# A change to a kernel

A Trainium2 kernel in Tile. Each change is traced through the code before it is run; then its result is given, and at the end why.

## The inputs

From the reference program:

~~~python
D_MODEL = 1024
BATCH = 1
SEQ = 512
DEPTH = 1
NORM_EPS = 1e-6
CHUNK = 128
N_BRANCHES = 2
GMLP_WIDTH = D_MODEL
GMLP_GROUPS = 8
GMLP_GROUP_DIM = GMLP_WIDTH // GMLP_GROUPS
SSM_EXPAND = 2
D_INNER = SSM_EXPAND * D_MODEL
HEAD_DIM = 64
N_SSM_HEADS = D_INNER // HEAD_DIM
N_SSM_GROUPS = 8
HEADS_PER_GROUP = N_SSM_HEADS // N_SSM_GROUPS
D_STATE = 128
CONV_WIDTH = 4
CONV_DIM = D_INNER + 2 * N_SSM_GROUPS * D_STATE
SSM_NORM_GROUP = D_INNER // N_SSM_GROUPS
D_FF = 4 * D_MODEL
IN_PROJ_DIM = 2 * GMLP_WIDTH + D_INNER + CONV_DIM + N_SSM_HEADS + N_BRANCHES * D_MODEL
_SPLITS = tuple(np.cumsum([2 * GMLP_WIDTH, D_INNER, CONV_DIM, N_SSM_HEADS]).tolist())
kernel_name = "hybrid_gmlp_ssd_gated_block"
_first_inputs = setup_inputs
_narrow_inputs = setup_inputs
~~~

The reference program's inputs, by name, type and shape:

~~~text
x: float32 [1, 512, 1024]
norm_mix_g: float32 [1, 1024]
w_in: float32 [1, 1024, 10272]
conv_w: float32 [1, 4, 1, 4096]
conv_b: float32 [1, 4096]
dt_bias: float32 [1, 32]
a_log: float32 [1, 32]
d_skip: float32 [1, 32]
ssm_norm_g: float32 [1, 2048]
v_norm_g: float32 [1, 1024]
v_norm_b: float32 [1, 1024]
w_spatial: float32 [1, 8, 128, 128]
b_spatial: float32 [1, 8, 128]
b_gates: float32 [1, 2048]
w_proj_a: float32 [1, 1024, 1024]
w_proj_b: float32 [1, 2048, 1024]
w_out: float32 [1, 1024, 1024]
norm_mlp_g: float32 [1, 1024]
w_mlp_up: float32 [1, 1024, 4096]
w_mlp_down: float32 [1, 4096, 1024]
norm_final_g: float32 [1024]
~~~

## The kernel

This version passes the check below.

~~~python
import collections
import heapq
from contextlib import ExitStack
import numpy as np
import concourse.bass as bass
import concourse.tile as tile
from concourse import mybir
from concourse._compat import with_exitstack
F32 = mybir.dt.float32
F32R = mybir.dt.float32r
AF = mybir.ActivationFunctionType
ALU = mybir.AluOpType
PSUM = bass.MemoryType.PSUM
DRAM = bass.MemoryType.DRAM
P = 128
T = 512
NT = T // P
DM = 1024
KD = DM // P
NH = 32
NG = 8
R = NH // NG
HD = 64
DFF = 4096
NQ = 4
EPS = 1e-6
SD, SA, SI, SS, SB, SC = 9, (12, 20), 8, 7, 9, 9
H2D = 0, 1.5, 2.5, 5.5, .4, 2.2, .6, 6, 8.5, 8.5
NR = 4
FIRST = {5: (9, 8), 6: (10, 9)}
ON_DVE = 3, 5
AHEAD = {(4, 0): (7, 1), (4, 1): (9, 2), (2, 0): (10, 5), (2, 1): (11, 6)}
HALVES, B12 = (0, 2, 1, 3), 6
HPAD = 16, 32, 32, 32, 32, 32, 32, 48
WARM = 2, 0
PV_CONVW, PV_CONVB, PV_BG, PV_SSMG = 0, 128, 160, 176
PV_N = 192
SL = 1024
VW = 352
NV = 12
@with_exitstack
def block_kernel(ctx: ExitStack, tc: tile.TileContext, x, w_v, w_all, w_up, wspt, pvec, hvec, g_mix, g_mlp, g_fin, v_g, v_b,
                 b_sp, out):
    nc = tc.nc
    def pool(name, bufs=1, **kw):
        return tc.tile_pool(name=name, bufs=bufs, reuse_waits="tile", **kw)
    const = ctx.enter_context(pool("const"))
    wpool = ctx.enter_context(pool("wpool"))
    ps = ctx.enter_context(pool("ps", space=PSUM))
    dram = ctx.enter_context(pool("dram", space=DRAM))
    small = ctx.enter_context(pool("small"))
    dtp = ctx.enter_context(pool("dtp"))
    big = ctx.enter_context(pool("big"))
    def acc_tile():
        return ps.tile([P, T], F32, tag="acc", name="acc", bufs=4)
    def sm_tile():
        return ps.tile([P, T], F32, tag="sm", name="sm", bufs=4)
    class Slabs:
        def __init__(self):
            self.ready, self.raws, self.loaded = [], [], 0
            self.todo = collections.deque()
            self.early = False
        def load(self):
            raw = wpool.tile([P, SL], F32, tag="wraw", name="wraw", bufs=2)
            if self.loaded < NV:
                raw = raw[:, :2 * VW]
                nc.sync.dma_start(raw, w_v[self.loaded])
            else:
                nc.sync.dma_start(raw, w_all[self.loaded - NV])
            self.raws.append(raw)
            self.loaded += 1
        def slab(self):
            if not self.raws:
                self.load()
            r = parts_of(self.raws.pop(0))
            while self.early and len(self.raws) < 2 and self.loaded < NV + w_all.shape[0] - 8 * NQ:
                self.load()
            return r
        def make(self):
            if self.todo:
                self.ready.append(self.todo.popleft()())
        def ahead(self, n):
            while len(self.ready) < n and self.todo:
                self.make()
        def take(self, ahead=2):
            if not self.ready:
                self.make()
            s = self.ready.pop(0)
            self.ahead(ahead)
            return s
    def parts_of(raw, pair=None):
        n = raw.shape[-1]
        hi, lo = pair or (wpool.tile([P, SL], F32R, tag=n_, name=n_, bufs=4)[:, :n] for n_ in ("whi", "wlo"))
        nc.scalar.copy(hi, raw)
        nc.vector.tensor_sub(lo, raw, hi.bitcast(F32))
        return hi, lo
    slabs = Slabs()
    slabs.todo.extend([slabs.slab] * (NV + w_all.shape[0] - 8 * NQ))
    class Weave:
        def __init__(self):
            self.now, self.due, self.seq = 0.0, [], 0
        def at(self, delay, fn):
            heapq.heappush(self.due, (self.now + delay, self.seq, fn))
            self.seq += 1
        def step(self, d=1.0):
            self.now += d
            while self.due and self.due[0][0] <= self.now:
                heapq.heappop(self.due)[2]()
        def flush(self):
            while self.due:
                heapq.heappop(self.due)[2]()
    wv = Weave()
    def mm3(o, st, mv, first, last, d=1.0):
        nc.tensor.matmul(o, st[0], mv[1], start=first, stop=False)
        nc.tensor.matmul(o, st[1], mv[0], start=False, stop=False)
        nc.tensor.matmul(o, st[0], mv[0], start=False, stop=last)
        wv.step(d)
    def trio(o, st, mv, first, last, d=0.5):
        for i, (a, b) in enumerate(((0, 1), (1, 0), (0, 0))):
            nc.tensor.matmul(o, st[a], mv[b], start=first and i == 0, stop=last and i == 2, skip_group_check=True)
        wv.step(d)
    def cut(pair, *idx):
        return tuple(a[(slice(None),) + idx] for a in pair)
    def wk(w, k, n=P):
        return cut(w, slice(k * n, (k + 1) * n))
    def tsl(t):
        return slice(t * P, (t + 1) * P)
    def tok_major(actT, evac, order="slabs", n=T, halve_last=False, ahead=2):
        accs = [acc_tile()[:, :n] for _ in range(NT)]
        def unit(t, kk, w):
            for j in range(2):
                k = 2 * kk + j
                mm3(accs[t], cut(actT, k, tsl(t)), wk(w, j, n), k == 0, k == KD - 1, n / T)
        if order == "slabs":
            for kk in range(4):
                w = slabs.take()
                for t in range(NT):
                    unit(t, kk, w)
                    if kk == 3:
                        evac(t, accs[t])
        else:
            ws = [slabs.take(0)]
            last = [accs[-1][:, 0:256], sm_tile()[:, 0:256]] if halve_last else []
            def half(hf, kk):
                for j in range(2):
                    k = 2 * kk + j
                    w = cut(ws[kk], slice(j * T + hf * 256, j * T + (hf + 1) * 256))
                    mm3(last[hf], cut(actT, k, tsl(NT - 1)), w, k == 0, k == KD - 1, 0.5)
            slabs.ahead(2)
            for t in range(NT - len(last) // 2):
                unit(t, 0, ws[0])
            for hf in range(len(last)):
                half(hf, 0)
            ws += [slabs.take(0) for _ in range(3)]
            slabs.ahead(1)
            for t in range(NT - len(last) // 2):
                for kk in (1, 2, 3):
                    unit(t, kk, ws[kk])
                    if ahead > 2 and t == NT - 1 and kk == 1:
                        slabs.ahead(2)
                evac(t, accs[t])
            for hf in range(len(last)):
                for kk in (1, 2, 3):
                    half(hf, kk)
                evac(NT - 1, last[hf], hf)
    def chan_major(actT, evac, n=1, ahead=2):
        for i in range(n):
            w = slabs.take(ahead)
            acc = acc_tile()
            for k in range(KD):
                mm3(acc, wk(w, k), cut(actT, k), k == 0, k == KD - 1)
            evac(i, acc)
    pv = const.tile([P, PV_N], F32, name="pv")
    hv = const.tile([P, 96], F32, name="hv")
    def rms_scale(ss):
        ms = small.tile([P, 1], F32, tag="rms_ms", name="rms_ms", bufs=4)
        nc.vector.tensor_scalar(ms, ss, 1.0 / DM, EPS, ALU.mult, ALU.add)
        rs = small.tile([P, 1], F32, tag="rms_rs", name="rms_rs", bufs=4)
        nc.gpsimd.tensor_tensor(rs, ms, mhalf, ALU.pow)
        return rs
    def rms_norm(xt, gs, work):
        h = work.tile([P, DM], F32, tag="rms_h", name="rms_h", bufs=2)
        ss = small.tile([P, 1], F32, tag="rms_ss", name="rms_ss", bufs=4)
        nc.scalar.activation(h, xt, AF.Square, accum_out=ss)
        rs = rms_scale(ss)
        for b in range(2):
            hb = slice(b * T, (b + 1) * T)
            nc.vector.scalar_tensor_tensor(h[:, hb], xt[:, hb], rs, gs[b], ALU.mult, ALU.mult)
        return h
    def half_T(h, t, b, actT):
        pt = sm_tile()
        for j in range(4):
            nc.tensor.transpose(pt[:, tsl(j)], h[:, tsl(4 * b + j)], ident)
        ptv = pt.rearrange("p (j q) -> p j q", j=4)
        hi, lo = cut(actT, slice(4 * b, 4 * b + 4), tsl(t))
        nc.scalar.copy(hi, ptv)
        nc.vector.tensor_sub(lo, ptv, hi.bitcast(F32))
    def to_T(h, t, actT):
        for b in range(2):
            half_T(h, t, b, actT)
    ht_cm = pool("htp")
    htp = ht_cm.__enter__()
    hT = tuple(htp.tile([P, KD, T], F32R, name=n) for n in ("hTh", "hTl"))
    mA = big.tile([P, KD, T], F32, tag="big", name="mA")
    NC = NT * NH
    dt, ddt, ecs, cdec, ncs = (dtp.tile([P, NT, NH], F32, name=n) for n in ("dt", "ddt", "ecs", "cdec", "ncs"))
    csd = dram.tile([NT, NH, P], F32, name="csd")
    def flat(a):
        return a.rearrange("p t h -> p (t h)")
    ya_cm = pool("ya")
    yap = ya_cm.__enter__()
    yA = tuple(yap.tile([P, KD, T], F32R, name=n) for n in ("yah", "yal"))
    gm_cm = pool("gm")
    gm = gm_cm.__enter__()
    v = gm.tile([P, NT, DM], F32, name="v")
    ph0_cm = pool("ph0")
    ph0 = ph0_cm.__enter__()
    grow = ph0.tile([1, DM], F32, name="grow")
    xts = [ph0.tile([P, DM], F32, tag="xt", name="xt", bufs=4) for _ in range(NT)]
    halves = [slice(0, T), slice(T, DM)]
    with tc.manual_schedule():
        nc.scalar.dma_start(grow, g_mix[None, :])
        def load_x(t, parts=1):
            for b in range(parts):
                hb = slice(b * DM // parts, (b + 1) * DM // parts)
                nc.sync.dma_start(xts[t][:, hb], x[t * P:(t + 1) * P, hb])
        raws = [wpool.tile([P, SL], F32, tag="wraw", name="wraw", bufs=2) for _ in range(2)]
        vh = [slice(0, VW), slice(VW, 2 * VW)]
        load_x(0, 2)
        load_x(1)
        for i in range(2):
            for b in range(2):
                nc.sync.dma_start(raws[i][:, vh[b]], w_v[i, :, vh[b]])
        load_x(2)
        load_x(3)
        nc.sync.dma_start(hv, hvec.partition_broadcast(P))
        slabs.loaded = 2
        for _ in range(2):
            slabs.todo.popleft()
        ones = const.tile([P, P], F32, name="ones")
        nc.gpsimd.memset(ones, 1.0)
        ident = const.tile([P, P], F32, name="ident")
        nc.gpsimd.affine_select(ident, ones, pattern=[[-1, P]], base=0, channel_multiplier=1,
                                compare_op=ALU.is_equal, fill=0.0)
        mhalf = small.tile([P, 16], F32, name="mhalf")[:, 0:1]
        nc.gpsimd.memset(mhalf, -0.5)
        triu = const.tile([P, P], F32, name="triu")
        nc.gpsimd.affine_select(triu, ones, pattern=[[1, P]], base=0, channel_multiplier=-1,
                                compare_op=ALU.is_ge, fill=0.0)
        warm = acc_tile()
        def keep_warm(n):
            for _ in range(n):
                nc.tensor.matmul(warm[:, :P], ident, ident, start=True, stop=True)
        keep_warm(WARM[0])
        gps = []
        for b in range(2):
            gp = sm_tile()
            nc.tensor.matmul(gp, ones[0:1, :], grow[:, halves[b]], start=True, stop=True)
            gps.append(gp)
        keep_warm(WARM[1])
        hs, rs = [], []
        sq = ph0.tile([P, DM], F32, tag="rms_sq", name="rms_sq", bufs=1)
        parts = [tuple(wpool.tile([P, SL], F32R, tag=n, name=n, bufs=4) for n in ("whi", "wlo")) for _ in range(2)]
        def square(t, n=1):
            ss = [small.tile([P, 1], F32, tag="rms_ss", name="rms_ss", bufs=4) for _ in range(n)]
            for b in range(n):
                hb = slice(b * DM // n, (b + 1) * DM // n)
                nc.scalar.activation(sq[:, hb], xts[t][:, hb], AF.Square, accum_out=ss[b])
            if n == 2:
                nc.vector.tensor_add(ss[0], ss[0], ss[1])
            rs.append(rms_scale(ss[0]))
        def gain(t):
            h = ph0.tile([P, DM], F32, tag="rms_h", name="rms_h", bufs=2)
            for b in range(2):
                nc.vector.scalar_tensor_tensor(h[:, halves[b]], xts[t][:, halves[b]], rs[t], gps[b], ALU.mult, ALU.mult)
            hs.append(h)
        def part(i, b, eng):
            if eng is None:
                nc.scalar.copy(parts[i][0][:, b], raws[i][:, b])
            else:
                eng.tensor_sub(parts[i][1][:, b], raws[i][:, b], parts[i][0][:, b].bitcast(F32))
        accs = [acc_tile()[:, :VW] for _ in range(NT)]
        def vstep(t, k):
            w = cut(parts[k // 2], vh[k % 2])
            st = cut(hT, k, tsl(t))
            for i, (a, b) in enumerate(((0, 0), (1, 0), (0, 1))):
                nc.tensor.matmul(accs[t], st[a], w[b], start=k == 0 and i == 0, stop=False)
            wv.step(VW / T)
        def hi_part(i, b):
            part(i, vh[b], None)
        def lo_part(i, b, eng):
            part(i, vh[b], eng)
        square(0, 2)
        gain(0)
        square(1)
        hi_part(0, 0)
        half_T(hs[0], 0, 0, hT)
        lo_part(0, 0, nc.gpsimd)
        hi_part(0, 1)
        half_T(hs[0], 0, 1, hT)
        lo_part(0, 1, nc.gpsimd)
        vstep(0, 0)
        vstep(0, 1)
        gain(1)
        for b in range(2):
            hi_part(1, b)
        lo_part(1, 0, nc.vector)
        lo_part(1, 1, nc.gpsimd)
        square(2)
        to_T(hs[1], 1, hT)
        vstep(0, 2)
        vstep(0, 3)
        gain(2)
        square(3)
        for k in range(2):
            vstep(1, k)
        to_T(hs[2], 2, hT)
        for k in range(2, 4):
            vstep(1, k)
        gain(3)
        for k in range(2):
            vstep(2, k)
        to_T(hs[3], 3, hT)
        for k in range(2, 4):
            vstep(2, k)
        slabs.make()
        slabs.make()
        for k in range(4):
            vstep(3, k)
    ph0_cm.__exit__(None, None, None)
    nc.sync.dma_start(pv, pvec)
    dtw_cm = pool("dtw")
    dtw = dtw_cm.__enter__()
    xr = dtw.tile([P, NT, NH], F32, name="dt_x")
    da = dtw.tile([P, NT, NH], F32, name="dt_da")
    cs = dtw.tile([P, NT, NH], F32, name="cs")
    for kk in (2, 3):
        w = slabs.take()
        for t in range(NT):
            for j in range(2):
                k = 2 * kk + j
                mm3(accs[t], cut(hT, k, tsl(t)), wk(w, j, VW), k == 0, k == KD - 1, VW / T)
            if kk == 3:
                nc.scalar.activation(v[:, t, 0:VW - NH], accs[t][:, NH:VW], AF.Gelu)
                nc.vector.tensor_add(xr[:, t, :], accs[t][:, 0:NH], hv[:, 0:NH])
    def dt_side():
        def softplus():
            xf = flat(xr)
            ax, e, d, u, u2, q = (dtw.tile([P, NC], F32, name=f"dt_{i}") for i in range(6))
            nc.vector.scalar_tensor_tensor(ax, xf, -1.0, xf, ALU.mult, ALU.max)
            nc.scalar.activation(e, ax, AF.Exp, scale=-1.0)
            aexp = dtw.tile([P, NH], F32, name="dt_a")
            nc.scalar.activation(aexp, hv[:, 32:64], AF.Exp)
            nc.vector.tensor_scalar_add(d, e, 2.0)
            nc.vector.reciprocal(d, d)
            nc.vector.tensor_mul(u, e, d)
            nc.vector.tensor_mul(u2, u, u)
            nc.vector.tensor_scalar_mul(q, u2, 1.0 / 15.0)
            for m in (13, 11, 9, 7, 5, 3):
                nc.vector.scalar_tensor_tensor(q, q, 1.0 / m, u2, ALU.add, ALU.mult)
            nc.vector.scalar_tensor_tensor(q, q, 1.0, u, ALU.add, ALU.mult)
            nc.vector.tensor_scalar_max(xf, xf, 0.0)
            nc.vector.scalar_tensor_tensor(flat(dt), q, 2.0, xf, ALU.mult, ALU.add)
            nc.vector.tensor_tensor(da, dt, aexp[:, None, :].broadcast_to([P, NT, NH]), ALU.mult)
            nc.vector.tensor_scalar_mul(flat(da), flat(da), -1.0)
        def cumulate():
            cps = sm_tile()
            nc.tensor.matmul(cps[:, 0:NC], triu, flat(da), start=True, stop=True)
            nc.tensor.matmul(cps[:, NC:2 * NC], ones, flat(da), start=True, stop=True)
            nc.vector.tensor_copy(flat(cs), cps[:, 0:NC])
            nc.vector.tensor_scalar_mul(flat(ncs), flat(cs), -1.0)
            nc.scalar.activation(flat(ecs), cps[:, 0:NC], AF.Exp)
            nc.scalar.activation(flat(cdec), cps[:, NC:2 * NC], AF.Exp)
            nc.vector.tensor_sub(flat(ddt), cps[:, NC:2 * NC], flat(cs))
            nc.scalar.activation(flat(ddt), flat(ddt), AF.Exp)
            nc.vector.tensor_mul(flat(ddt), flat(ddt), flat(dt))
        def store():
            tps = sm_tile()
            nc.tensor.transpose(tps[:, 0:P], flat(cs), ident)
            csT = dtw.tile([P, P], F32, name="csT")
            nc.vector.tensor_copy(csT, tps[:, 0:P])
            nc.sync.dma_start(csd.rearrange("t h l -> (t h) l"), csT)
        softplus()
        wv.at(20, cumulate)
        wv.at(28, store)
    dt_side()
    gm2_cm = pool("gm2")
    gm2 = gm2_cm.__enter__()
    wsp = gm2.tile([P, NG, P], F32, name="wsp")
    nc.sync.dma_start(wsp, wspt)
    nc.gpsimd.tensor_tensor(wsp, wsp, triu[:, None, :].broadcast_to([P, NG, P]), ALU.mult)
    bsp = gm2.tile([P, NG, P], F32, name="bsp")
    nc.sync.dma_start(bsp, b_sp.partition_broadcast(P))
    vgb = gm2.tile([P, DM], F32, name="vgb")
    nc.sync.dma_start(vgb, v_g.partition_broadcast(P))
    vbb = gm2.tile([P, DM], F32, name="vbb")
    nc.sync.dma_start(vbb, v_b.partition_broadcast(P))
    def v_evac(t, acc):
        nc.scalar.activation(v[:, t, DM - VW:DM], acc, AF.Gelu)
        st = small.tile([P, 2, 6], F32, tag="bnst", name="bnst", bufs=2)
        for i in range(2):
            nc.vector.bn_stats(st[:, i, :], v[:, t, i * T:(i + 1) * T])
        mv = small.tile([P, 2], F32, tag="bnmv", name="bnmv", bufs=2)
        nc.vector.bn_aggr(mv, st.rearrange("p a b -> p (a b)"))
        rs = small.tile([P, 1], F32, tag="bnrs", name="bnrs", bufs=2)
        nc.vector.tensor_scalar_add(mv[:, 1:2], mv[:, 1:2], EPS)
        nc.gpsimd.tensor_tensor(rs, mv[:, 1:2], mhalf, ALU.pow)
        nc.vector.scalar_tensor_tensor(v[:, t, :], v[:, t, :], mv[:, 0:1], vgb, ALU.subtract, ALU.mult)
        nc.vector.scalar_tensor_tensor(v[:, t, :], v[:, t, :], rs, vbb, ALU.mult, ALU.add)
    def v_mid(t, acc):
        nc.scalar.activation(v[:, t, VW - NH:2 * VW - NH], acc, AF.Gelu)
    tok_major(hT, v_mid, n=VW)
    tok_major(hT, v_evac, n=VW)
    def ga_evac(n, acc):
        nc.scalar.activation(mA[:, n, :], acc, AF.Sigmoid, bias=pv[:, PV_BG + n:PV_BG + n + 1])
    chan_major(hT, ga_evac, KD)
    wv.flush()
    for g in range(NG):
        s = gm.tile([P, NT, P], F32, tag="s", name="s", bufs=2)
        def mix(g=g, s=s):
            sp = sm_tile()
            for t in range(NT):
                nc.tensor.matmul(sp[:, tsl(t)], v[:, t, tsl(g)], wsp[:, g, :], start=True, stop=True)
            nc.vector.tensor_tensor(s, sp.rearrange("p (t q) -> p t q", t=NT),
                                    bsp[:, g:g + 1, :].broadcast_to([P, NT, P]), ALU.add)
        def u_evac(_, acc, g=g, s=s):
            u = gm.tile([P, T], F32, tag="u", name="u", bufs=2)
            nc.scalar.activation(u, acc, AF.Gelu)
            sf = s.rearrange("p t q -> p (t q)")
            nc.vector.tensor_mul(sf, sf, u)
            nc.scalar.copy(yA[0][:, g, :], sf)
            nc.vector.tensor_sub(yA[1][:, g, :], sf, yA[0][:, g, :].bitcast(F32))
        wv.at(2, mix)
        chan_major(hT, u_evac)
    gm2_cm.__exit__(None, None, None)
    dtw_cm.__exit__(None, None, None)
    gm_cm.__exit__(None, None, None)
    def pa_evac(n, acc):
        nc.vector.tensor_mul(mA[:, n, :], acc, mA[:, n, :])
    chan_major(yA, pa_evac, KD)
    ya_cm.__exit__(None, None, None)
    ybp_cm = pool("ybp")
    ybp = ybp_cm.__enter__()
    yB = tuple(ybp.tile([P, KD, T], F32R, name=n) for n in ("yBh", "yBl"))
    pB = ybp.tile([P, KD, T], F32, name="pB")
    sd_cm = pool("ssd")
    sd = sd_cm.__enter__()
    zcur = {}
    def z_pair(gp):
        def z_evac(t, acc):
            zs = sd.tile([P, T], F32, tag="zs", name="zs", bufs=NT)
            nc.scalar.activation(zs, acc, AF.Silu)
            zcur[t] = gp, zs
        tok_major(hT, z_evac)
    def xbc(g):
        xc = sd.tile([P, 4, T], F32, tag="xc", name="xc", bufs=2)
        def conv(i, acc):
            ct = (2 * g, 2 * g + 1, 16 + g, 24 + g)[i]
            cw = pv[:, PV_CONVW + 4 * ct:PV_CONVW + 4 * ct + 4]
            cv = sd.tile([P, T], F32, tag="cv", name="cv", bufs=2)
            nc.scalar.activation(cv, acc, AF.Identity, scale=cw[:, 3:4], bias=pv[:, PV_CONVB + ct:PV_CONVB + ct + 1])
            for s_ in (1, 2, 3):
                nc.vector.scalar_tensor_tensor(cv[:, s_:], acc[:, :T - s_], cw[:, 3 - s_:4 - s_], cv[:, s_:],
                                               ALU.mult, ALU.add)
            nc.scalar.activation(xc[:, i, :], cv, AF.Silu)
        chan_major(hT, conv, 4)
        return xc
    def ssd(g, xc, last_delay=None):
        h0, h1 = R * g, R * (g + 1)
        st = {}
        def bc(a, c):
            return a[:, c, h0:h1].unsqueeze(2).broadcast_to([P, R, HD])
        def r4(a):
            return a.rearrange("p (r d) -> p r d", r=R)
        def two(a, n, tag, bufs, on_dve=False):
            hi, lo = (sd.tile([P, n], F32R, tag=tag + x_, name=tag + x_, bufs=bufs) for x_ in "hl")
            if on_dve:
                nc.vector.tensor_copy(hi, a)
            else:
                nc.scalar.copy(hi, a)
            nc.vector.tensor_sub(lo, a, hi.bitcast(F32))
            return hi, lo
        def mm3s(o, a, b):
            nc.tensor.matmul(o, a[0], b[1], start=True, stop=False)
            nc.tensor.matmul(o, a[1], b[0], start=False, stop=False)
            nc.tensor.matmul(o, a[0], b[0], start=False, stop=True)
        def decay(hf):
            lm = sd.tile([P, 2, R, P], F32, tag="lm", name="lm", bufs=2)
            for j in range(2):
                nc.sync.dma_start(lm[:, j], csd[2 * hf + j, h0:h1, :].partition_broadcast(P))
            lmf = lm.rearrange("p j r q -> p (j r q)")
            for j in range(2):
                for r in range(R):
                    nc.vector.tensor_scalar(lm[:, j, r, :], lm[:, j, r, :], ncs[:, 2 * hf + j, h0 + r:h0 + r + 1], None,
                                            ALU.add)
                st["lm", 2 * hf + j] = lm[:, j]
            nc.gpsimd.affine_select(lm, lm, pattern=[[0, 2], [0, R], [1, P]], base=0, channel_multiplier=-1,
                                    compare_op=ALU.is_ge, fill=-1e30)
            nc.scalar.activation(lmf, lmf, AF.Exp)
        def stage_a(c):
            if c == 0:
                st["cT"] = two(xc[:, 3, :], T, "cT", 1)
                st["yg"] = sd.tile([P, NT, 256], F32, tag="yg", name="yg", bufs=1)
                st["ss"] = small.tile([P, NT], F32, tag="yss", name="yss", bufs=2)
            cl = tsl(c)
            sx = sm_tile()
            nc.tensor.matmul(sx[:, 3 * P:4 * P], xc[:, 2, cl], xc[:, 3, cl], start=True, stop=True)
            for i in range(3):
                nc.tensor.transpose(sx[:, tsl(i)], xc[:, i, cl], ident)
            lm = st["lm", c]
            xb = sd.tile([P, 256], F32, tag="xb", name="xb", bufs=2)
            nc.scalar.copy(xb, sx[:, 0:256])
            xb4 = r4(xb)
            nc.vector.tensor_tensor(lm, lm, sx[:, None, 3 * P:4 * P].broadcast_to([P, R, P]), ALU.mult)
            if c < NT - 1:
                bT = two(sx[:, 2 * P:3 * P], P, "bT", 2)
            xdt = sd.tile([P, R, HD], F32, tag="xdt", name="xdt", bufs=2)
            nc.gpsimd.tensor_tensor(xdt, xb4, bc(dt, c), ALU.mult)
            if c < NT - 1:
                xdd = sd.tile([P, 256], F32, tag="xdd", name="xdd", bufs=1)
                nc.gpsimd.tensor_tensor(r4(xdd), xb4, bc(ddt, c), ALU.mult)
                st["s", c] = bT, two(xdd, 256, "xdd2", 2, True)
            xD = sd.tile([P, 256], F32, tag="xD", name="xD", bufs=2)
            nc.gpsimd.tensor_tensor(r4(xD), xb4, hv[:, 64 + h0:64 + h1].unsqueeze(2).broadcast_to([P, R, HD]), ALU.mult)
            st[c] = lm, xdt, xD
        def stage_s(c):
            hs = st.get("hs")
            stp = sm_tile()
            mm3s(stp[:, 0:256], *st["s", c])
            hn = sd.tile([P, 256], F32, tag="hs", name="hs", bufs=2)
            if c == 0:
                nc.vector.tensor_copy(hn, stp[:, 0:256])
            else:
                nc.vector.tensor_tensor(r4(hn), r4(hs), bc(cdec, c), ALU.mult)
                nc.vector.tensor_add(hn, hn, stp[:, 0:256])
            st["hs"] = hn
            st["h2", c] = two(hn, 256, "hs2", 2)
        def stage_b(c):
            lm, xdt, xD = st.pop(c)
            yp = sm_tile()
            if c > 0:
                mm3s(yp[:, 256:512], cut(st["cT"], tsl(c)), st["h2", c - 1])
            for r in range(R):
                nc.tensor.matmul(yp[:, r * HD:(r + 1) * HD], lm[:, r, :], xdt[:, r, :], start=True, stop=True)
            yv = st["yg"][:, c, :]
            if c > 0:
                nc.vector.tensor_tensor(r4(yv), r4(yp[:, 256:512]), bc(ecs, c), ALU.mult)
                nc.gpsimd.tensor_tensor(xD, xD, yv, ALU.add)
            nc.vector.tensor_add(yv, yp[:, 0:256], xD)
            gp, zs = zcur[c]
            assert gp == g // 2
            nc.vector.tensor_mul(yv, yv, zs[:, (g % 2) * 256:(g % 2) * 256 + 256])
            nc.scalar.activation(xD, yv, AF.Square, accum_out=st["ss"][:, c:c + 1])
            ms = st["ss"][:, c:c + 1]
            rs = small.tile([P, 1], F32, tag="yrs", name="yrs", bufs=4)
            nc.vector.tensor_scalar(ms, ms, 1.0 / 256, EPS, ALU.mult, ALU.add)
            nc.gpsimd.tensor_tensor(rs, ms, mhalf, ALU.pow)
            nc.vector.tensor_scalar_mul(yv, yv, rs)
        def stage_c(j):
            tp = sm_tile()
            for c in range(NT):
                nc.tensor.transpose(tp[:, tsl(c)], st["yg"][:, c, tsl(j)], ident)
            i = 2 * g + j
            sg = pv[:, PV_SSMG + i:PV_SSMG + i + 1]
            hi, lo = cut(yB, i % KD)
            nc.scalar.activation(hi, tp, AF.Copy, scale=sg)
            nc.vector.scalar_tensor_tensor(lo, tp, sg, hi.bitcast(F32), ALU.mult, ALU.subtract)
        sa = SA[g % 2]
        for hf in range(2):
            wv.at(sa - SD + 2 * SI * hf, lambda hf=hf: decay(hf))
        for c in range(NT):
            wv.at(sa + SI * c, lambda c=c: stage_a(c))
            if c < NT - 1:
                wv.at(sa + SI * c + SS, lambda c=c: stage_s(c))
            wv.at(sa + SI * c + SB, lambda c=c: stage_b(c))
        for j in range(2):
            wv.at(last_delay or sa + SI * 3 + SB + SC + j, lambda j=j: stage_c(j))
    def pb1_evac(n, acc):
        nc.scalar.copy(pB[:, n, :], acc)
    for g in range(NG):
        xc = xbc(g)
        if g % 2 == 0:
            z_pair(g // 2)
        ssd(g, xc, last_delay=KD * KD + 2 if g == 4 else None)
        if g == 4:
            chan_major(yB, pb1_evac, KD)
    def gb_evac(n, acc):
        sg = sd.tile([P, T], F32, tag="cv", name="sgb", bufs=2)
        nc.scalar.activation(sg, acc, AF.Sigmoid, bias=pv[:, PV_BG + KD + n:PV_BG + KD + n + 1])
        nc.vector.tensor_mul(pB[:, n, :], pB[:, n, :], sg)
        nc.vector.tensor_add(mA[:, n, :], mA[:, n, :], pB[:, n, :])
        nc.vector.tensor_copy(pB[:, n, :], sg)
    chan_major(hT, gb_evac, KD)
    wv.flush()
    sd_cm.__exit__(None, None, None)
    nr_cm = pool("n2r", side="right")
    nr = nr_cm.__enter__()
    nr.tile([P, 24], F32, name="nr_pad")
    mg_cm = pool("mg", side="right")
    mg = mg_cm.__enter__()
    mg_t = tuple(mg.tile([P, KD, T], F32R, name=n) for n in ("mh", "ml"))
    def pb2_evac(n, acc):
        m = mg.tile([P, T], F32, tag="m", name="m", bufs=2)
        nc.vector.tensor_mul(m, acc, pB[:, n, :])
        nc.vector.tensor_add(m, m, mA[:, n, :])
        hi, lo = cut(mg_t, n)
        nc.scalar.copy(hi, m)
        nc.vector.tensor_sub(lo, m, hi.bitcast(F32))
    chan_major(yB, pb2_evac, KD)
    x1 = big.tile([P, NT, DM], F32, tag="big", name="x1")
    for t in range(NT):
        nc.sync.dma_start(x1[:, t, :], x[t * P:(t + 1) * P, :])
    def res_evac(nh):
        def evac(t, acc):
            xs = x1[:, t, nh * T:(nh + 1) * T]
            nc.vector.tensor_add(xs, acc, xs)
        return evac
    ybp_cm.__exit__(None, None, None)
    ht_cm.__exit__(None, None, None)
    tok_major(mg_t, res_evac(0))
    n2 = ctx.enter_context(pool("n2"))
    gbc = nr.tile([P, DM], F32, name="gbc2")
    nc.sync.dma_start(gbc, g_mlp.partition_broadcast(P))
    h2 = nr.tile([P, KD, T], F32, name="h2")
    hq = {}
    for k in range(1, 8):
        n2.tile([P, HPAD[k - 1]], F32, name=f"hq_pad{k}")
        hq[k] = tuple(n2.tile([P, 4, 256], F32R, name=f"hq{k}{x_}") for x_ in "hl")
    n2.tile([P, HPAD[7]], F32, name="hq_pad8")
    b11, b12, b21, b22 = (h2[:, 4 * j:4 * j + 4, 256 * l:256 * l + 256] for j in range(2) for l in range(2))
    def quad(k, a):
        nc.scalar.copy(hq[k][0], a)
        nc.vector.tensor_sub(hq[k][1], a, hq[k][0].bitcast(F32))
    def h2_b12():
        quad(B12, b12)
        quad(3, b22)
    def h2_t1():
        nc.vector.tensor_sub(b12, b11, b12)
        quad(5, b12)
    def h2_t234():
        nc.vector.tensor_add(b22, b22, b12)
        nc.vector.tensor_sub(b11, b11, b22)
        nc.vector.tensor_sub(b21, b21, b22)
    def h2_tile(h, t):
        for b in range(2):
            pt = sm_tile()
            for j in range(4):
                nc.tensor.transpose(pt[:, tsl(j)], h[:, tsl(4 * b + j)], ident)
            nc.scalar.copy(h2[:, 4 * b:4 * b + 4, tsl(t)], pt.rearrange("p (j q) -> p j q", j=4))
    steps = {}
    def n2_evac(t, acc):
        res_evac(1)(t, acc)
        xt, h = x1[:, t, :], nr.tile([P, DM], F32, tag="rms_h", name="rms_h", bufs=1)
        ss = small.tile([P, 1], F32, tag="rms_ss", name="rms_ss", bufs=4)
        rs = []
        def square():
            nc.scalar.activation(hq[3][0].rearrange("p k t -> p (k t)"), xt, AF.Square, accum_out=ss)
        def gain():
            for b in range(2):
                hb = slice(b * T, (b + 1) * T)
                nc.vector.scalar_tensor_tensor(h[:, hb], xt[:, hb], rs[0], gbc[:, hb], ALU.mult, ALU.mult)
        def scale():
            rs.append(rms_scale(ss))
        steps[t] = square, scale, gain, lambda: h2_tile(h, t)
        for i in range(3 if t < 2 else 0):
            wv.at(H2D[i], steps[t][i])
        if t < 2:
            wv.at(H2D[3], steps[t][3])
        elif t == 2:
            wv.at(H2D[4], lambda: quad(5, b11))
            wv.at(H2D[4] + 8, lambda: [nc.scalar.activation(a, b.bitcast(F32), AF.Copy, scale=-1.0) for a, b in zip(hq[1], hq[5])])
            wv.at(H2D[5], square)
        else:
            quad(2, b21)
            square()
            for f in (steps[2][1], steps[2][2], scale):
                f()
            for d, f in zip(H2D[6:], (gain, steps[2][3], steps[3][3], h2_b12)):
                wv.at(d, f)
    rp = ctx.enter_context(pool("utiles"))
    tiles = [rp.tile([P, SL], F32, name=f"ut{i}") for i in range(7)]
    later = [(0, 1), (0, 2), (0, 5), (0, 6), (0, 3), (0, 7), (1, 1), (0, 4), (1, 2), (1, 5), (1, 6), (1, 3), (1, 7)]
    items = []
    for qd in range(NQ):
        if qd == 0:
            items += [("c", 0)] + [("p", 1, k) for k in (1, 2)] + [("c", 1)] + [("p", 1, k) for k in (6, 5, 7, 3, 4)]
        else:
            items += [("p", 2 * qd + u, k) for u, k in later]
        items += [("s", qd, 1, c) for c in range(2)] + [("p", 2 * qd + 1, 4)] * (qd > 0)
        items += [("s", qd, k, c) for k in (5, 6, 2, 7, 3, 4) for c in range(2)]
    place = {it: j for j, it in enumerate(items)}
    sums_at, need = collections.defaultdict(list), []
    for u in range(2, 2 * NQ):
        j = place["p", u, 5]
        dve = u in ON_DVE
        ds = dict(zip((1, 3, 2, 4), ((7, 6, 4, 2) if dve else (8, 7, 5, 3)) if u % 2 else (8, 7, 4, 2)))
        for n in (1, 3, 2, 4):
            sums_at[j - ds[n]].append((u, n, dve or (u % 2 == 0 and n == 4)))
        s1, m = j - ds[1], lambda k: place["p", u, k] - 3
        need += [(s1, 0, (u, None), None if dve else 2), (s1 if dve else j - ds[3], 1, (u, 2), 2),
                 (min(m(1), j - ds[3]), 2, (u, 0), 0), (min(m(2), j - ds[4]), 3, (u, 1), 1), (s1 if dve else m(4), 4, (u, 3), 3)]
    for n, d in ((1, 0), (3, 0), (2, 0), (4, 3)):
        sums_at[d].append((1, n, n == 4))
    DB = w_all.shape[0] - 8 * NQ
    for qd in range(NQ):
        for c in range(2):
            at = lambda k: place["s", qd, k, c]
            ds = {1: at(5) - 8, 2: at(6) - 6, 3: at(7) - 8, 4: at(3) - 6}
            made = lambda k: place["p", 2 * qd, 1] + AHEAD[k, c][0] if qd == NQ - 1 and (k, c) in AHEAD else at(k) - 3
            for n in ds:
                sums_at[ds[n]].append(((qd, c), n, False))
            need += [(ds[1], 5, ((qd, c), None), 2), (made(1), 6, ((qd, c), 0), 0), (made(2), 7, ((qd, c), 1), 1),
                     (ds[3], 8, ((qd, c), 2), 2), (made(4), 9, ((qd, c), 3), 3)]
    need.sort(key=lambda n: n[:2])
    def source(u, i):
        return w_up[4 * u + i] if isinstance(u, int) else w_all[DB + 8 * u[0] + 2 * i + u[1]]
    class Quarters:
        def __init__(self):
            self.free, self.at = list(tiles), {}
            self.todo = [((0, i), i) for i in HALVES] + [((1, i), i) for i in range(4)] + [((1, None), 2)]
            self.todo += [n[2:] for n in need]
        def pump(self):
            while self.free and self.todo:
                t = self.free.pop(0)
                key, i = self.todo.pop(0)
                if i is not None:
                    nc.sync.dma_start(t, source(key[0], i))
                self.at[key] = t
        def sum(self, u, n, dve):
            self.pump()
            at = lambda i: self.at[u, i]
            o, a, b, src = {1: (None, 2, 3, 3), 2: (0, 0, None, None), 3: (2, 2, 0, 0), 4: (1, 1, 0, None)}[n]
            if dve:
                nc.vector.tensor_add(at(o), at(a), at(b))
            else:
                nc.gpsimd.dma_start(at(o), at(b) if src is None else source(u, src), accum_op=ALU.add)
            if n == 4 and not isinstance(u, int):
                self.drop(u, 0)
        def make(self, u, k, pair=None):
            self.pump()
            i = {1: 0, 2: 1, 5: None, 6: 0, 3: 1, 7: 2, 4: 3}[k]
            r = parts_of(self.at[u, i], pair)
            if k > 2 and (k != 6 or isinstance(u, int)):
                self.drop(u, i)
            return r
        def raw(self, i):
            self.pump()
            r = parts_of(self.at[0, i])
            self.drop(0, i)
            return r
        def drop(self, u, i):
            self.free.append(self.at.pop((u, i)))
            self.pump()
    up = Quarters()
    done_ahead, ahead_at = {}, {place["p", 2 * NQ - 2, 1] + j: (k, c, h) for (k, c), (j, h) in AHEAD.items()}
    slabs.todo.extend((lambda i=i: up.raw(i)) for i in HALVES)
    for it in items[4:]:
        if it[0] == "p":
            slabs.todo.append(lambda it=it: up.make(*it[1:]))
        else:
            slabs.todo.append(lambda it=it: done_ahead.pop(it, None) or up.make((it[1], it[3]), it[2]))
    slabs.early = True
    man = ExitStack()
    man.enter_context(tc.manual_schedule())
    def n2_evac_(t, acc):
        n2_evac(t, acc)
        if t == 0:
            for k, j in ((1, 7), (2, 4)):
                early.append(up.make(1, k, [a.rearrange("p k t -> p (k t)") for a in hq[j]]))
    early = []
    up.pump()
    tok_major(mg_t, n2_evac_, order="tokens", ahead=3)
    slabs.ahead(4)
    slabs.ready += early
    mg_cm.__exit__(None, None, None)
    mp = ctx.enter_context(pool("mlp"))
    tiles.append(mp.tile([P, SL], F32, name="ut7"))
    up.free += [tiles[7]] + [wpool.tile([P, SL], F32, tag="wraw", name="wraw", bufs=2) for _ in range(2)]
    gfb = mp.tile([P, DM], F32, name="gfb")
    nc.sync.dma_start(gfb, g_fin.partition_broadcast(P))
    banks = [acc_tile() for _ in range(4)]
    bank_a, bank_c, bank_d = (banks[0], banks[3]), banks[1], banks[2]
    bank_0 = [bank_d, bank_a[0], sm_tile(), sm_tile()]
    def h2_end():
        slabs.ahead(2)
        quad(B12, b22)
        quad(4, b21)
    def h2_end2():
        pass
    kept = {}
    aTs = {}
    after, last = collections.defaultdict(list), collections.defaultdict(list)
    def new_act(qd):
        aTs[qd] = ap.tile([P, KD, T], F32, tag="a", name="a", bufs=1)
    prs = {}
    def down_pair(qd, k):
        a = aTs[qd]
        q11, q12, q21, q22 = (a[:, 4 * j:4 * j + 4, 256 * l:256 * l + 256] for j in range(2) for l in range(2))
        q = {1: q11, 5: q11, 6: q11, 2: q21, 7: q12, 3: q22, 4: q21}[k]
        hi, lo = prs[k] = tuple(ap.tile([P, 4, 256], F32R, tag=n, name=n, bufs=3) for n in ("prh", "prl"))
        if k == 1:
            nc.scalar.activation(hi, q, AF.Copy, scale=-1.0)
            nc.vector.scalar_tensor_tensor(lo, q, -1.0, hi.bitcast(F32), ALU.mult, ALU.subtract)
        else:
            nc.scalar.copy(hi, q)
            nc.vector.tensor_sub(lo, q, hi.bitcast(F32))
    def down_sum(qd, k):
        a = aTs[qd]
        q11, q12, q21, q22 = (a[:, 4 * j:4 * j + 4, 256 * l:256 * l + 256] for j in range(2) for l in range(2))
        if k == 5:
            nc.vector.tensor_sub(q11, q11, q12)
        elif k == 6:
            nc.vector.tensor_add(q11, q11, q22)
        elif k == 7:
            nc.vector.tensor_sub(q12, q12, q22)
        else:
            nc.vector.tensor_sub(q21, q21, q11)
    def down_evac(qd, k):
        i, l, bank, op = {1: (0, 0, "a", "sub"), 5: (1, 1, "d", "sub"), 6: (0, 1, "a", "sub"), 2: (0, 0, "c", "add"),
                          7: (1, 1, "a", "add"), 3: (0, 1, "d", "add"), 4: (1, 0, "a", "add")}[k]
        if qd == NQ - 1 and k in (2, 7, 3):
            if k == 7:
                nc.vector.tensor_add(x1[:, 1, T:DM], x1[:, 1, T:DM], dbank["a"][1])
            fin(*((2 * l + t, i, dbank[bank][t], None) for t in range(2)))
            return
        for t in range(2):
            xs = x1[:, 2 * l + t, i * T:(i + 1) * T]
            (nc.vector.tensor_sub if op == "sub" else nc.vector.tensor_add)(xs, xs, dbank[bank][t])
    dbank = {}
    pairs_at = collections.defaultdict(list)
    for qd in range(NQ):
        for k, lead, lsum in ((1, 3, None), (5, 3, 4), (6, 3, 3), (2, 3, None), (7, 3, 5), (3, 3, None), (4, 3, 4)):
            at = place["s", qd, k, 0]
            if qd == 0 and k == 1:
                continue
            if qd == 0 and k in FIRST:
                pairs_at[FIRST[k][0]].append((down_pair, 0, k))
                if len(FIRST[k]) > 1:
                    pairs_at[FIRST[k][1]].append((down_sum, 0, k))
                continue
            if lsum is not None:
                pairs_at[at - lsum].append((down_sum, qd, k))
            pairs_at[at - lead].append((down_pair, qd, k))
    def keep(u, k, bank):
        t = mp.tile([P, T], F32, tag="kept", name="kept", bufs=4)
        nc.scalar.copy(t, bank)
        kept[u, k] = t
    def act(j, u, i, l, src):
        r_ = mp.tile([P, 2, 256], F32, tag="relu", name="relu", bufs=2)
        nc.scalar.activation(r_, src.rearrange("p (c t) -> p c t", c=2), AF.Relu)
        n = 4 * (u % 2) + 2 * i
        nc.scalar.activation(aTs[u // 2][:, n:n + 2, 256 * l:256 * l + 256], r_, AF.Square)
    def evac(j, u, k, bank):
        if k in (1, 5, 6):
            keep(u, k, bank)
        elif k == 4:
            after[j].append(lambda: act(j, u, 1, 0, bank))
        else:
            k0, i, l = {2: (1, 0, 0), 3: (6, 0, 1), 7: (5, 1, 1)}[k]
            t = kept.pop((u, k0))
            nc.vector.tensor_sub(t, bank, t)
            jj = j if u > 1 or k != 2 else 2 * NR + 1
            after[jj].append(lambda: act(jj, u, i, l, t))
    def act0(n, bank):
        r_ = mp.tile([P, T], F32, tag="relu", name="relu", bufs=2)
        nc.scalar.activation(r_, bank, AF.Relu)
        nc.scalar.activation(aTs[0][:, n], r_, AF.Square)
    sums = [[] for _ in range(NT)]
    def fin(*jobs):
        cols, sq = [], []
        for t, i, acc, part in jobs:
            n = acc.shape[-1]
            c0 = i * T + (part or 0) * n
            cols.append(slice(c0, c0 + n))
            xs = x1[:, t, cols[-1]]
            nc.vector.tensor_add(xs, acc, xs)
            r_ = mp.tile([P, T], F32, tag="relu", name="relu", bufs=2)
            sq.append(small.tile([P, 1], F32, tag="fss", name="fss", bufs=12))
            nc.scalar.activation(r_[:, :n], xs, AF.Square, accum_out=sq[-1])
        for (t, i, acc, part), c, ss in zip(jobs, cols, sq):
            nc.vector.tensor_scalar(ss, ss, 1.0 / DM, sums[t][-1] if sums[t] else EPS, ALU.mult, ALU.add)
            if not sums[t]:
                nc.vector.tensor_mul(x1[:, t, c], x1[:, t, c], gfb[:, c])
            elif part != 0:
                rs = small.tile([P, 1], F32, tag="rms_rs", name="rms_rs", bufs=4)
                nc.gpsimd.tensor_tensor(rs, ss, mhalf, ALU.pow)
                leave.append((t, i, rs, T if part is None else acc.shape[-1]))
            sums[t].append(ss)
    leave = []
    def fin_out():
        for t, i, rs, w in leave:
            o = aTs[NQ - 1][:, 2 * t:2 * t + 2].rearrange("p k t -> p (k t)")
            for c0 in range(0, T, w):
                a, b = (slice(h * T + c0, h * T + c0 + w) for h in (1 - i, i))
                nc.scalar.activation(o[:, a], x1[:, t, a], AF.Copy, scale=rs)
                nc.vector.scalar_tensor_tensor(o[:, b], x1[:, t, b], rs, gfb[:, b], ALU.mult, ALU.mult)
                for c in (a, b):
                    nc.sync.dma_start(out[t * P:(t + 1) * P, c], o[:, c])
        leave.clear()
    BANK = {2: lambda u: bank_c, 5: lambda u: bank_d if u > 1 else bank_c, 3: lambda u: bank_d if u > 1 else bank_c}
    accs = {}
    for j, it in enumerate(items):
        if j and items[j - 1][0] == "p":
            _, u, k = items[j - 1]
            evac(j, u, k, BANK.get(k, lambda u: bank_a[u % 2])(u))
        done = items[j - 1][1:3] if j and items[j - 1][0] == "s" and items[j - 1][3] == 1 else None
        late = done in ((NQ - 1, 2), (NQ - 1, 7))
        if done and not late:
            down_evac(*done)
        if j == NR:
            wv.flush()
            nr_cm.__exit__(None, None, None)
            ap = ctx.enter_context(pool("act"))
            new_act(0)
            for n in range(4):
                after[j + n].append(lambda n=n: act0(n, bank_0[n]))
            after[j + 3].append(lambda: down_pair(0, 1))
        for u, n, dve in sums_at.pop(j, ()):
            up.sum(u, n, dve)
        for f in last.pop(j, ()):
            f()
        if j < NR:
            w = slabs.take(0) if j in (1, 2) else None
        else:
            w = slabs.take(3)
        if j in ahead_at:
            k, c, h = ahead_at[j]
            done_ahead["s", NQ - 1, k, c] = up.make((NQ - 1, c), k, [a.rearrange("p k t -> p (k t)") for a in hq[h]])
        for f, *a in pairs_at.pop(j, ()):
            f(*a)
        if late:
            down_evac(*done)
        for f in after.pop(j, ()):
            f()
        if it[0] == "c":
            half = it[1]
            if half == 0:
                ws = [slabs.take(0) for _ in range(4)]
            for jk in range(2):
                mv = hq[((5, 2), (B12, 3))[half][jk]]
                for n in range(4):
                    for kt in range(4):
                        trio(bank_0[n][:, 256 * half:256 * half + 256], wk(ws[2 * jk + n // 2], 4 * (n % 2) + kt),
                             cut(mv, kt), half == jk == kt == 0, jk == 1 and kt == 3)
                if half == 1:
                    (h2_end, h2_end2)[jk]()
            continue
        if j == 1:
            h2_t1()
        elif j == 2:
            h2_t234()
            quad(7, b11)
        if it[0] == "p":
            _, u, k = it
            if k == 1 and u % 2 == 0 and u:
                new_act(u // 2)
            bank = BANK.get(k, lambda u: bank_a[u % 2])(u)
            for c in range(2):
                for kt in range(4):
                    trio(bank[:, 256 * c:256 * c + 256], wk(w, 4 * c + kt), cut(hq[k], kt),
                         k in (1, 2, 5) and c == 0 and kt == 0, kt == 3)
        elif it[0] == "s":
            _, qd, k, c = it
            if k == 1 and c == 0:
                for n in "ad":
                    dbank[n] = [sm_tile() for _ in range(2)]
                dbank["c"] = [bank_c, bank_d]
            bank = dbank[{2: "c", 5: "d", 3: "d"}.get(k, "a")]
            def part(o, t, c, b, w, first=False, last=False, d=1.0):
                trio(o, cut(prs[k], 2 * c + b, tsl(t)), w, first, last, d)
            if (qd, k) != (NQ - 1, 4):
                for t in range(2):
                    for b in range(2):
                        part(bank[t], t, c, b, wk(w, b, T), k in (1, 2, 5) and c == b == 0, c == b == 1)
                continue
            ws[c:] = [w]
            for b in range(2):
                part(bank[0], 0, c, b, wk(w, b, T), last=c == b == 1)
            if c == 1:
                fin_out()
                fin((0, 1, bank[0], None))
                fin_out()
                for hf in range(2):
                    o = dbank["c"][hf][:, 0:256]
                    for c, b in ((0, 0), (0, 1), (1, 0), (1, 1)):
                        part(o, 1, c, b, wk(ws[c], 2 * b + hf, 256), c == b == 0, c == b == 1, 0.5)
                fin(*((1, 1, dbank["c"][hf][:, 0:256], hf) for hf in range(2)))
                fin_out()
    man.close()
def _stationary(w):
    k, n = w.shape
    return w.reshape(k // P, P, n // P, P).transpose(2, 1, 0, 3).reshape(n // P, P, k)
def _moving(w):
    k, n = w.shape
    return w.reshape(k // 256, 2, P, n // T, T).transpose(3, 0, 2, 1, 4).reshape(n // T, k // 256, P, SL)
def _quarters(w):
    n = w.shape[1]
    q = w.reshape(2, 4, P, n // T, 2, 2, P).transpose(3, 4, 0, 2, 5, 1, 6)
    return q.reshape(n // T * 4, P, SL)
def _layout(x, norm_mix_g, w_in, conv_w, conv_b, dt_bias, a_log, d_skip, ssm_norm_g, v_norm_g, v_norm_b,
            w_spatial, b_spatial, b_gates, w_proj_a, w_proj_b, w_out, norm_mlp_g, w_mlp_up, w_mlp_down, norm_final_g):
    w = w_in[0]
    uv, z, xbc, dt, gates = np.split(w, [2048, 4096, 8192, 8224], axis=1)
    vd = np.concatenate([dt, uv[:, 1024:]], axis=1)
    wv = vd.reshape(KD // 2, 2, P, 3, VW).transpose(3, 0, 2, 1, 4).reshape(NV, P, 2 * VW)
    mz = _moving(z)
    xt = _stationary(xbc)
    gt = _stationary(gates)
    stream = [gt[:8], _stationary(uv[:, :1024]), _stationary(w_proj_a[0])]
    for g in range(NG):
        stream.append(xt[[2 * g, 2 * g + 1, 16 + g, 24 + g]])
        if g % 2 == 0:
            stream.append(mz[g // 2])
        if g == 4:
            stream.append(_stationary(w_proj_b[0][:1024]))
    stream += [gt[8:], _stationary(w_proj_b[0][1024:])]
    mo = _moving(w_out[0])
    stream += [mo[0], mo[1]]
    for qd in range(4):
        dn = _moving(w_mlp_down[0][1024 * qd:1024 * (qd + 1)])
        stream += [dn[0], dn[1]]
    cw = conv_w[0, :, 0, :].reshape(4, 32, P).transpose(2, 1, 0).reshape(P, 128)
    pvec = np.concatenate([cw, conv_b[0].reshape(32, P).T, b_gates[0].reshape(16, P).T,
                           ssm_norm_g[0].reshape(16, P).T], axis=1)
    return {
        "x": x[0],
        "w_v": wv,
        "w_all": np.concatenate(stream, axis=0),
        "w_up": _quarters(w_mlp_up[0]),
        "wspt": w_spatial[0].transpose(2, 0, 1),
        "pvec": pvec,
        "hvec": np.concatenate([dt_bias[0], a_log[0], d_skip[0]]),
        "g_mix": norm_mix_g[0], "g_mlp": norm_mlp_g[0], "g_fin": norm_final_g,
        "v_g": v_norm_g[0], "v_b": v_norm_b[0], "b_sp": b_spatial[0],
    }
def kernel(**inputs):
    import concourse.bacc as bacc
    from concourse.bass_utils import run_bass_kernel_spmd
    host = {k: np.ascontiguousarray(v) for k, v in _layout(**{k: np.asarray(v) for k, v in inputs.items()}).items()}
    nc = bacc.Bacc("TRN2", target_bir_lowering=False, num_devices=1)
    args = [nc.dram_tensor(f"in_{k}", a.shape, mybir.dt.from_np(a.dtype), kind="ExternalInput").ap()
            for k, a in host.items()]
    args.append(nc.dram_tensor("out_0", (T, DM), F32, kind="ExternalOutput").ap())
    with tile.TileContext(nc) as tc:
        block_kernel(tc, *args)
    r = run_bass_kernel_spmd(nc, [{f"in_{k}": a for k, a in host.items()}], core_ids=[0])
    return np.asarray(r.results[0]["out_0"]).reshape(1, T, DM)
~~~

## The check

Each version is built for the chip and then run in the instruction-level simulator with its race detector on. The run must end, and the outputs must be finite and agree with the reference within bounds. A version can fail by a data race, a semaphore race, a deadlock, NaN or inf, wrong values, a read of memory that it has not written, or a refusal by the build. The simulator fills memory that was never written with NaN and refuses most reads of bytes that still belong to an earlier tile. Tile gives a tile its slot at its first write; tiles of one tag take their slots in the order in which the code first writes them, while other ready work may be reordered; a deadlock over slots is found when the kernel is built.

## Change 1, to the kernel above

~~~diff
--- before.py
+++ after.py
@@ -25,7 +25,7 @@
 NQ = 4
 EPS = 1e-6
 SD, SA, SI, SS, SB, SC = 9, (12, 20), 8, 7, 9, 9
-H2D = 0, 1.5, 2.5, 5.5, .4, 2.2, .6, 6, 8.5, 8.5
+H2D = 0, 1.5, 2.5, 7, .4, 2.2, .6, 6, 10.5, 10.5
 NR = 4
 FIRST = {5: (9, 8), 6: (10, 9)}
 ON_DVE = 3, 5
~~~

### Trace

1. The diff has one hunk, the tuple `H2D`. Index 3 goes from 5.5 to 7, and indices 8 and 9 go from 8.5 to 10.5. Index 3 is the delay of `steps[t][3]` (`h2_tile`) for t = 0 and 1. Indices 8 and 9 are the delays of `steps[3][3]` and `h2_b12`. Touched buffers are `h2`, the `rms_h` slot (bufs=1), the `sm` PSUM tiles and the `hq` pairs. No shape or allocation changes.

2. The clock. `tok_major(mg_t, n2_evac_, order="tokens", ahead=3)` has n = T, so each `mm3` steps 1.0. After the four kk = 0 units, each token tile runs kk = 1, 2, 3 with two `mm3` each, which is 6 steps, then `evac`. With T0 the clock at evac 0, T1 = T0+6, T2 = T0+12 and T3 = T0+18. `step` fires callbacks with `self.due[0][0] <= self.now`, in order of due time and then sequence number.

3. Index 3 at t = 0: does the later `h2_tile(0)` collide with the next `rms_h` write, given one buffer? `gain` for t = 0 is due at T0+2.5 and fires at T0+3. `h2_tile(h, 0)` is due at T0+7 and fires at T0+7. `gain` for t = 1 is due at T1+2.5 = T0+8.5 and fires at T0+9. The transposes reading h of tile 0 are therefore emitted before the slot's next write. Closed by `wv.at(H2D[i], steps[t][i])` with i = 2.

4. Index 3 at t = 1: `h2_tile(h, 1)` was due at T1+5.5 = T2-0.5, so it fired on the step reaching T2, before evac 2. Now it is due at T1+7 = T2+1. The next user of `rms_h`, `gain` of t = 2, is called directly in evac 3 at T2+6, so the slot order holds.

5. Does anything read tile 1's part of `h2` before T2+1? Evac 2 registers `wv.at(H2D[4], lambda: quad(5, b11))` with `H2D[4]` = 0.4, due at T2+0.4. The first step after evac 2 reaches T2+1, and both callbacks are ripe on it. The heap pops T2+0.4 before T2+1, so `quad(5, b11)` is emitted before `h2_tile(h, 1)`. Sequence numbers do not matter, because the due times differ by 0.6.

6. Which bytes does that read cover? `b11` has j = 0, l = 0: `h2[:, 0:4, 0:256]`. `h2_tile` writes `h2[:, 4 * b:4 * b + 4, tsl(t)]`, that is columns 0:128 for t = 0 and 128:256 for t = 1. At T2+1 only columns 0:128 have been written. `quad` does `nc.scalar.copy(hq[k][0], a)` and then a `tensor_sub` reading the same `a`, so columns 128:256 are read with no earlier writer.

7. Can something else have filled them? `h2 = nr.tile([P, KD, T], F32, name="h2")` is one fresh tile. Its writers are `h2_tile`, `h2_t1` and `h2_t234`; the last two run at items 1 and 2. None precedes T2+1 on columns 128:256. Tile's dependencies follow program order, so the late write becomes a write-after-read and cannot move ahead of the copy; the code is also inside `tc.manual_schedule()`. The bytes are either never written or left over from an earlier tile at that address; both are refused as a bad read.

8. Is the result used? `hq[5]` is the moving operand in `mv = hq[((5, 2), (B12, 3))[half][jk]]` for item ("c", 0), and at T2+8.4 it is negated into `hq[1]`. Its next rewrite, `quad(5, b12)` in `h2_t1`, is at j = 1, after item 0. So bad data would also reach the output.

9. Indices 8 and 9: are `h2_tile(h, 3)` and `h2_b12` still in time? Item 0 runs 2·4·4 trios of 0.5, 16 units after T3. Both are due at T3+10.5, with `h2_tile` pushed first, so it fires first. `h2_t1`, which overwrites `b12`, waits for j = 1, at T3+16. `quad(B12, b12)` and `quad(3, b22)` thus see tiles 2 (T3+6) and 3 written, and item ("c", 1) reads `hq[6]` and `hq[3]` later still. Those two values close.

10. Weighing: slot order and the tail of the schedule hold. The fault is index 3 at t = 1: tile 1's transposed block is written after `quad(5, b11)` reads it. The order is set by fixed due times while the instructions are traced, so it is certain on every schedule. The ScalarE copy of `b11` should be the first refused instruction, ahead of NaN at the output. The forecast is a read of unwritten or foreign bytes.

Verdict before the run: it reads memory that it has not written, or goes out of bounds (chance of passing: 3 in 100).

### Result

The version read memory that it had not written, or went out of bounds.

~~~text
RuntimeError: Attempt to read data for sbuf tensor h2_6089 (id: 878) accessed memory that's potentially conflicting with
  - bTh_5343 (line 476, id: 785)
  - xdd2h_5351 (line 476, id: 789)
  - bTl_5425 (line 476, 
~~~

## Trying a fix

Steps 5 to 7 found this: the refused tensor `h2_6089` (id 878) is `b11` read by `quad(5, b11)`. The visible names `bTh_5343`, `xdd2h_5351` and `bTl_5425` are earlier `two` tiles of `ssd`, whose leftover bytes fill columns 128:256. The list is cut there.

~~~diff
--- before.py
+++ after.py
@@ -26,5 +26,5 @@
 EPS = 1e-6
 SD, SA, SI, SS, SB, SC = 9, (12, 20), 8, 7, 9, 9
-H2D = 0, 1.5, 2.5, 7, .4, 2.2, .6, 6, 10.5, 10.5
+H2D = 0, 1.5, 2.5, 6.2, .4, 2.2, .6, 6, 10.5, 10.5
 NR = 4
 FIRST = {5: (9, 8), 6: (10, 9)}
~~~

With 6.2, `h2_tile(h, 1)` is due at T2+0.2, ahead of `quad(5, b11)` at T2+0.4. Both still fire on the step to T2+1, so the postponed tile step is kept and all of `b11` is written first. Tile 0 fires at T0+7, before `gain` of tile 1 at T0+9. The tail values stay at 10.5, inside item 0's 16 units. The remaining risk is a slot wait among the `sm` tiles, which looks small. Chance of passing: 93 in 100.

The patched version passed the check.

The pass confirms that tile 1's block now comes before `quad(5, b11)`. This cures the fault: both still fire on the step to T2+1, tile 0 keeps its step, and only the value 7 is given up. The try says leftover bytes "fill columns 128:256"; the message gives no columns, which come from steps 6 and 7. `H2D[4]` above 1 is another, untested place. The patched version was not run on a chip.

## Why change 1 failed

The deciding rule comes from the code: `wv.step` pops callbacks by due time, so the delays fix the order of emission, and Tile then takes dependencies in that order. A write emitted after the read cannot supply it. The passing kernel was protected by 5.5: tile 1's callback was due at T2-0.5 and fired at T2, before evac 2 registered the read.

A chip would be harmed too: `hq[5]` is a moving operand of item `("c", 0)` and is negated into `hq[1]`, so stale data enters the sums (not run).

The trace in hindsight. Step 5 decided it, with step 6 supplying the columns; both hold. Steps 3 and 4 recount: `gain` of tile 1 fires at T0+9, after `h2_tile` at T0+7, and the old delay fired at T2. Step 9 also recounts: 32 trios of 0.5 make 16 units, beyond 10.5, and the patched version keeps both 10.5 values and passes. Step 7 left open whether the bytes were never written or left over; the message settles it as bytes of other tiles. As the check is described, most reads of an earlier tile's bytes are refused, and a read of memory that was never written fails too. Which instruction was refused, named in step 10, is likely but not printed.

To carry over. When a delay in a software-woven schedule grows, recompute its due time against the callbacks and direct calls that it may now come after, and check that every block a read covers is written by code emitted before that read.
